# A change to a kernel

A Trainium2 kernel in Tile for eight cores. Each change is traced through the code before it is run; then its result is given, and at the end why.

## The inputs

From the reference program:

~~~python
D_MODEL = 1024
BATCH = 1
SEQ = 1024
DEPTH = 1
N_HEADS = 8
N_KV_HEADS = 2
HEAD_DIM = 64
GQA_GROUP = N_HEADS // N_KV_HEADS
ATTN_DIM = N_HEADS * HEAD_DIM
KV_DIM = N_KV_HEADS * HEAD_DIM
WINDOW = 128
ATTN_BLOCK = 128
ROT_DIM = HEAD_DIM // 4
ROPE_THETA = 500000.0
CONV_DIM = D_MODEL // 2
CONV_WIDTH = 3
SPLIT_SIZES = (ATTN_DIM, KV_DIM, KV_DIM, CONV_DIM, CONV_DIM, CONV_DIM, D_MODEL, D_MODEL)
PROJ_WIDTH = sum(SPLIT_SIZES)
SPLIT_POINTS = tuple(int(v) for v in np.cumsum(SPLIT_SIZES)[:-1])
N_GROUPS = 4
EXPERTS_PER_GROUP = 8
N_EXPERTS = N_GROUPS * EXPERTS_PER_GROUP
TOP_K = 2
D_FF_EXPERT = D_MODEL // 4
MOE_BLOCK = 128
NORM_EPS = 1e-6
MASK_VALUE = -1e30
kernel_name = "hybrid_swa_shortconv_hiermoe_encoder"
_drawn_inputs = setup_float32
def setup_float32(seed: int = 0) -> dict:
    key = jax.random.key(0)
    ks = jax.random.split(key, 20)
    f32 = jnp.float32
    def nrm(k, shape, fan_in):
        return jax.random.normal(k, shape, f32) * (fan_in ** -0.5)
    def gain(k, shape):
        return 1.0 + 0.02 * jax.random.normal(k, shape, f32)
    return {
        "x": jax.random.normal(ks[0], (BATCH, SEQ, D_MODEL), f32),
        "norm1_g": gain(ks[1], (DEPTH, D_MODEL)),
        "w_in": nrm(ks[2], (DEPTH, D_MODEL, PROJ_WIDTH), D_MODEL),
        "q_norm_g": gain(ks[3], (DEPTH, HEAD_DIM)),
        "k_norm_g": gain(ks[4], (DEPTH, HEAD_DIM)),
        "attn_sink": 0.5 * jax.random.normal(ks[5], (DEPTH, N_HEADS), f32),
        "conv_w": nrm(ks[6], (DEPTH, CONV_WIDTH, CONV_DIM), CONV_WIDTH),
        "conv_b": 0.02 * jax.random.normal(ks[7], (DEPTH, CONV_DIM), f32),
        "w_attn_proj": nrm(ks[8], (DEPTH, ATTN_DIM, D_MODEL), ATTN_DIM),
        "w_conv_proj": nrm(ks[9], (DEPTH, CONV_DIM, D_MODEL), CONV_DIM),
        "w_out": nrm(ks[10], (DEPTH, D_MODEL, D_MODEL), D_MODEL),
        "norm2_g": gain(ks[11], (DEPTH, D_MODEL)),
        "w_router_group": nrm(ks[12], (DEPTH, D_MODEL, N_GROUPS), D_MODEL),
        "b_router_group": 0.01 * jax.random.normal(ks[13], (DEPTH, N_GROUPS), f32),
        "w_router_expert": nrm(ks[14], (DEPTH, D_MODEL, N_EXPERTS), D_MODEL),
        "b_router_expert": 0.01 * jax.random.normal(ks[15], (DEPTH, N_EXPERTS), f32),
        "w_gate_e": nrm(ks[16], (DEPTH, N_EXPERTS, D_MODEL, D_FF_EXPERT), D_MODEL),
        "w_up_e": nrm(ks[17], (DEPTH, N_EXPERTS, D_MODEL, D_FF_EXPERT), D_MODEL),
        "w_down_e": nrm(ks[18], (DEPTH, N_EXPERTS, D_FF_EXPERT, D_MODEL), D_FF_EXPERT),
    }
def setup_float32(seed=0):
    import zlib
    import numpy as np
    out = dict(_drawn_inputs(seed))
    spreads = {}
    factors = {'q_norm_g': 7.428,
     'k_norm_g': 8.0,
     'attn_sink': 8.0,
     'conv_b': 3.126,
     'b_router_group': 7.681,
     'b_router_expert': 5.079}
    for name, (base, spread) in spreads.items():
        noise = np.random.default_rng([zlib.crc32(name.encode()), seed]).standard_normal(out[name].shape)
        drawn = base * np.exp(spread * noise) if base else spread * noise
        out[name] = __import__('jax').numpy.asarray(drawn.astype(out[name].dtype))
    for name, factor in factors.items():
        out[name] = (out[name] * factor).astype(out[name].dtype)
    return out
def setup_inputs():
    return {k: jnp.asarray(v).astype(jnp.bfloat16) for k, v in setup_float32(0).items()}
~~~

## The kernel

This version passes the check below. Parts that the changes do not touch are left out, as marked.

~~~python
import numpy as np
import ml_dtypes
import concourse.bass as bass
from concourse import mybir
from concourse.libnrt import ArmIdentity
from concourse.kernels.custom_comms.operand import get_peer_info
BF = mybir.dt.bfloat16
F32 = mybir.dt.float32
U32 = mybir.dt.uint32
I32 = mybir.dt.int32
ACT = mybir.ActivationFunctionType
OP = mybir.AluOpType
AX = mybir.AxisListType
G8 = [list(range(8))]
CAP = 20
CMAIN = 16
CEX = CAP - CMAIN
NEG = -1.0e30
PIECES = ((0, 256), (256, 512), (512, 768), (768, 1024))
COLS = ((0, 256), (256, 768), (768, 1024))
def input_shard_spec():
    return {}
# ... lines 23 to 53 left out
def kernel(tc, ins, outs):
# ... lines 55 to 60 left out
    CBW = cb_np.shape[2]
    pid = nc.sync.partition_id()
# ... lines 63 to 65 left out
    ):
        cbt = cp.tile([128, CBW], F32, name="cbt")
        x_own = cp.tile([128, 1024], BF, name="x_own")
# ... lines 69 to 76 left out
        rows = cp.tile([32, 128], BF, name="rows")
        vec = cp.tile([1, 136], BF, name="vec")
        vec2 = cp.tile([1, 40], BF, name="vec2")
        zz = cp.tile([128, 512], BF, name="zz")
        ones = cp.tile([1, 128], BF, name="ones")
        prm = cp.tile([128, 32], F32, name="prm")
        bc = cp.tile([128, 176], F32, name="bc")
        wr = cp.tile([128, 8, 40], BF, name="wr")
        wrg = cp.tile([128, 8, 40], BF, name="wrg")
        mhalf = cp.tile([128, 16], F32, name="mhalf")
        x1 = cp.tile([128, 1024], F32, name="x1")
        h2s = cp.tile([128, 1024], BF, name="h2s")
        ms2 = cp.tile([128, 2], F32, name="ms2")
        rs2 = cp.tile([128, 1], F32, name="rs2")
        L = cp.tile([128, 40], F32, name="L")
        onec = cp.tile([128, 1], BF, name="onec")
        wge, wue, wde = [], [], []
        chain = []
        def wload(out_, in_):
            d = nc.sync.dma_start(out=out_, in_=in_)
            if len(chain) >= 3:
                tc.add_manual_dep(d.ins, chain[-3].ins.name, mybir.DependencyInfo(mybir.DependencyClass.Sync, mybir.DependencyReason.DATA), reason="few loads in flight")
            chain.append(d)
        def load_expert(t, nm_, e):
            ge = nc.sync.snap(pid * 4 + e)
            wload(t[:], ins[nm_][0, bass.ds(ge, 1), :, :].rearrange("o (k p) n -> p (o k) n", p=128))
        for e in range(3):
            wge.append(wp.tile([128, 8, 256], BF, name=f"wge{e}"))
            wue.append(wp.tile([128, 8, 256], BF, name=f"wue{e}"))
        wap = wp.tile([128, 4, 1024], BF, name="wap")
        wcp = wp.tile([128, 4, 1024], BF, name="wcp")
        wout = wp.tile([128, 8, 1024], BF, name="wout")
        FA = [wp.tile([128, 8, hi - lo], BF, name=f"FA{lo}") for lo, hi in PIECES]
        PA = {ArmIdentity(k, n=128).logical: ArmIdentity(k, n=128).pa for k in range(128)}
        def incs(src, dst):
            return bin(get_peer_info(src, dst).peer_dma_mask).count("1")
        nc.gpsimd.memset(zz[:], 0.0)
# ... lines 114 to 118 left out
        act0 = cp.tile([128, 1], F32, name="act0")
        nc.scalar.activation(out=act0[:], in_=mhalf[:, 0:1], func=ACT.Tanh)
        with tc.sbuf_pool(name="pa", bufs=1) as ap, tc.psum_pool(name="ps", bufs=8) as pp:
            def bank(name, dtype=F32, n=512):
                return pp.tile([128, n], dtype, name=name, tag="bank")
            wq = ap.tile([128, 8, 512], BF, name="wq")
            wkv = ap.tile([128, 8, 256], BF, name="wkv")
            wcc = ap.tile([128, 8, 512], BF, name="wcc")
            wcx = ap.tile([128, 8, 512], BF, name="wcx")
            wcb = ap.tile([128, 8, 512], BF, name="wcb")
            wg4 = [ap.tile([128, 8, 512], BF, name=f"wg{n}") for n in range(4)]
            KV = [ap.tile([128, 640], BF, name=f"KV{b}") for b in range(3)]
            UE = [ap.tile([128, 4], F32, name=f"UE{b}") for b in range(2)]
            UR = [ap.tile([128, 4], F32, name=f"UR{b}") for b in range(2)]
# ... lines 133 to 137 left out
            nc.gpsimd.dma_start(out=vec[:, 64:128], in_=ins["k_norm_g"][:, :])
            nc.gpsimd.dma_start(out=vec[:, 128:136], in_=ins["attn_sink"][:, :])
            nc.scalar.dma_start(out=vec2[:, 0:4], in_=ins["b_router_group"][:, :])
            nc.scalar.dma_start(out=vec2[:, 8:40], in_=ins["b_router_expert"][:, :])
            def wload_cols(t, c0, n):
                src = w_in[0, :, c0:c0 + n].rearrange("(k p) n -> p k n", p=128)
                for kk in range(2):
                    wload(t[:, kk * 4:kk * 4 + 4, :], src[:, kk * 4:kk * 4 + 4, :])
# ... lines 146 to 162 left out
            wload(wr[:, :, 0:4], ins["w_router_group"][0].rearrange("(k p) n -> p k n", p=128))
            wload(wr[:, :, 8:40], ins["w_router_expert"][0].rearrange("(k p) n -> p k n", p=128))
            for e in range(2):
                load_expert(wge[e], "w_gate_e", e)
# ... lines 167 to 171 left out
            wm_ps = bank("wm_ps")
            def dummy(n):
                for _ in range(n):
                    nc.tensor.matmul(wm_ps[:], lhsT=zz[:, 0:128], rhs=zz[:], start=True, stop=True)
            dummy(9)
            hT = ap.tile([128, 8, 128], BF, name="hT")
            hL = ap.tile([128, 8, 128], BF, name="hL")
            junk = ap.tile([128, 1024], BF, name="junk")
            ms = ap.tile([128, 2], F32, name="ms")
            rs = ap.tile([128, 1], F32, name="rs")
            dg = ap.tile([128, 128], BF, name="dg")
            nc.scalar.activation(out=junk[:, 0:512], in_=x_own[:, 0:512], func=ACT.Square, scale=1.0 / 32, accum_out=ms[:, 0:1])
            nc.vector.scalar_tensor_tensor(out=junk[:, 512:1024], in0=x_own[:, 512:1024], scalar=1.0 / 1024, in1=x_own[:, 512:1024], op0=OP.mult, op1=OP.mult, accum_out=ms[:, 1:2])
            nc.vector.scalar_tensor_tensor(out=ms[:, 0:1], in0=ms[:, 0:1], scalar=1e-6, in1=ms[:, 1:2], op0=OP.add, op1=OP.add)
            nc.gpsimd.tensor_tensor(out=rs[:], in0=ms[:, 0:1], in1=mhalf[:, 0:1], op=OP.pow)
            pr_ps = bank("pr_ps", BF, 1024)
            nc.tensor.transpose(pr_ps[:, 0:32], rows[:], ident[0:32, 0:32])
            dummy(3)
# ... lines 190 to 198 left out
            bc_ps = bank("bc_ps")
            nc.tensor.matmul(bc_ps[:, 0:136], lhsT=ones[:], rhs=vec[:], start=True, stop=True)
            nc.vector.tensor_tensor(out=hT[:, 0:4, :], in0=hps[0][:].rearrange("p (k t) -> p k t", k=4), in1=g1[:, 0:4].unsqueeze(2).to_broadcast([128, 4, 128]), op=OP.mult)
            for k in range(4, 8):
# ... lines 203 to 208 left out
            kgt = cp.tile([128, 64], F32, name="kgt")
            qtab = cp.tile([128, 2, 16], F32, name="qtab")
            nsink = cp.tile([128, 8], F32, name="nsink")
# ... lines 212 to 217 left out
            qhl = ap.tile([128, 8, 2, 64], BF, name="qhl")
            khl = ap.tile([128, 2, 2, 2, 64], BF, name="khl")
# ... lines 220 to 228 left out
            def chan(ps, w, hf):
                for j in range(4):
                    for k in range(4 * hf, 4 * hf + 4):
                        nc.tensor.matmul(ps[:, j * 128:(j + 1) * 128], lhsT=w[:, k, j * 128:(j + 1) * 128], rhs=hT[:, k, :], start=(k == 0 and j == 0), stop=(k == 7 and j == 3))
            cc_ps = bank("cc_ps")
            chan(cc_ps, wcc, 0)
            def rope(dst, src, tab, n, nm):
                t1 = ap.tile([128, n, 16], F32, name="t1" + nm)
                t2 = ap.tile([128, n, 16], F32, name="t2" + nm)
                nc.vector.tensor_tensor(out=t2[:, :, 0:8], in0=src[:, :, 8:16], in1=tab[:, 1, 0:8].unsqueeze(1).to_broadcast([128, n, 8]), op=OP.mult)
                nc.vector.tensor_tensor(out=t2[:, :, 8:16], in0=src[:, :, 0:8], in1=tab[:, 1, 8:16].unsqueeze(1).to_broadcast([128, n, 8]), op=OP.mult)
                nc.vector.tensor_tensor(out=t1[:], in0=src[:, :, 0:16], in1=tab[:, 0].unsqueeze(1).to_broadcast([128, n, 16]), op=OP.mult)
                nc.vector.tensor_tensor(out=dst, in0=t1[:], in1=t2[:], op=OP.add)
            exch = tc.collective(replica_groups=G8, shared_outs=[KV[0][:], KV[2][:], UR[0][:], UR[1][:]], sems=2, alternate_barrier_sems=True)
            cx_ = exch.__enter__()
            def arms():
                for arm in tc.SwitchCoreId([mybir.EngineType.Pool], n=128):
                    r = arm.logical % 8
                    base = arm.logical - r
                    yield arm.pa, PA[base + (r + 1) % 8], PA[base + (r + 7) % 8]
            def send(me, dst, out_, in_, sem):
                pi = get_peer_info(me, dst)
                cx_.remote_dma(out_, in_, remote_sem=sem, pid=pi.peer_pid, routing_id=pi.peer_routing_id, dma_engine_mask=pi.peer_dma_mask)
            k3 = kv_ps[:, 0:128].rearrange("p (h d) -> p h d", h=2)
            sqk = ap.tile([128, 2, 64], F32, name="sqk")
            ssk = ap.tile([128, 2], F32, name="ssk")
            rk = ap.tile([128, 2], F32, name="rk")
            kn = ap.tile([128, 2, 64], F32, name="kn")
            q3 = q_ps[:].rearrange("p (h d) -> p h d", h=8)
            qr = ap.tile([128, 8, 16], F32, name="qr")
            sqq = ap.tile([128, 8, 64], F32, name="sqq")
            ssq = ap.tile([128, 8], F32, name="ssq")
            nrq = ap.tile([128, 8], F32, name="nrq")
            rq = ap.tile([128, 8], F32, name="rq")
            nc.scalar.activation(out=sqk[:], in_=k3, func=ACT.Square, scale=0.125)
            nc.vector.tensor_tensor(out=kn[:], in0=k3, in1=kgt[:].unsqueeze(1).to_broadcast([128, 2, 64]), op=OP.mult)
            nc.scalar.copy(out=KV[1][:, 512:640], in_=kv_ps[:, 128:256])
            nc.vector.tensor_reduce(out=ssk[:], in_=sqk[:], axis=AX.X, op=OP.add)
            nc.vector.tensor_scalar(ssk[:], ssk[:], 1e-6, None, OP.add)
            nc.gpsimd.tensor_tensor(out=rk[:], in0=ssk[:], in1=mhalf[:, 0:2], op=OP.pow)
# ... lines 269 to 283 left out
            nc.vector.tensor_tensor(out=qhl[:, :, 1, 0:16], in0=qr[:], in1=qhl[:, :, 0, 0:16], op=OP.subtract)
            nc.vector.tensor_reduce(out=ssq[:], in_=sqq[:], axis=AX.X, op=OP.add)
            nc.vector.tensor_scalar(ssq[:], ssq[:], 64e-6, None, OP.add)
            for me, nxt, prv in arms():
                send(me, nxt, KV[0][:], KV[1][:], cx_.sems[0])
                send(me, prv, KV[2][:], KV[1][:], cx_.sems[0])
                cx_.wait_inc(cx_.sems[0], incs(nxt, me) + incs(prv, me), acquire=[KV[0][:], KV[2][:]])
            nc.gpsimd.tensor_tensor(out=rq[:], in0=ssq[:], in1=mhalf[:, 0:8], op=OP.pow)
            qT = ap.tile([128, 8, 128], BF, name="qT")
# ... lines 293 to 298 left out
            cT = ap.tile([128, 4, 128], BF, name="cT")
            u = ap.tile([128, 4, 130], F32, name="u", tag="m00")
            cv = ap.tile([128, 4, 128], F32, name="cv", tag="m11")
            cxs = ap.tile([128, 512], F32, name="cxs", tag="m01")
# ... lines 303 to 309 left out
            for me, nxt, prv in arms():
                send(me, nxt, UR[0][:], UE[1][:], cx_.sems[1])
                send(me, prv, UR[1][:], UE[0][:], cx_.sems[1])
                cx_.wait_inc(cx_.sems[1], incs(nxt, me) + incs(prv, me), acquire=[UR[0][:], UR[1][:]])
            exch.__exit__(None, None, None)
            mx = ap.tile([128, 8], F32, name="mx")
            nm = ap.tile([128, 8], F32, name="nm")
            sm = ap.tile([128, 8], F32, name="sm")
            pr = ap.tile([128, 8, 384], BF, name="pr")
            pT = ap.tile([128, 8, 384], BF, name="pT")
            gps = {}
            ths = {}
            def gate_cols(i, d):
                if d == 0:
                    gps[i] = bank(f"g_ps{i}")
                for k in range(8):
                    nc.tensor.matmul(gps[i][:, d * 128:(d + 1) * 128], lhsT=wg4[i][:, k, d * 128:(d + 1) * 128], rhs=hT[:, k, :], start=(k == 0), stop=(k == 7))
            def tanh(i):
                ths[i] = ap.tile([128, 512], F32, name=f"th{i}")
                nc.scalar.activation(out=ths[i][:], in_=gps[i][:], func=ACT.Tanh, scale=0.5)
            def scores(h):
                s_ps = bank(f"s_ps{h}")
                for b in (1, 0, 2):
                    sb = slice(b * 128, (b + 1) * 128)
                    for z in range(2):
                        c0 = (2 * z + h // 4) * 128
                        nc.tensor.matmul(s_ps[:, sb], lhsT=qT[:, h, :], rhs=KV[b][:, c0:c0 + 128], start=(z == 0), stop=(z == 1 and b == 1))
                    if b != 1:
                        nc.tensor.matmul(s_ps[:, sb], lhsT=ident, rhs=mask[:, (b // 2) * 128:(b // 2 + 1) * 128], start=False, stop=True)
                nc.vector.tensor_reduce(out=mx[:, h:h + 1], in_=s_ps[:, 0:384], axis=AX.X, op=OP.max)
                nc.vector.scalar_tensor_tensor(out=nm[:, h:h + 1], in0=mx[:, h:h + 1], scalar=nrq[:, h:h + 1], in1=nsink[:, h:h + 1], op0=OP.mult, op1=OP.min)
                nc.scalar.activation(out=pr[:, h, :], in_=s_ps[:, 0:384], func=ACT.Exp, scale=rq[:, h:h + 1], bias=nm[:, h:h + 1], accum_out=sm[:, h:h + 1])
            def ptrans(h):
                pt_ps = bank(f"pt_ps{h}", BF, 1024)
                for b in range(3):
                    nc.tensor.transpose(pt_ps[:, b * 128:(b + 1) * 128], pr[:, h, b * 128:(b + 1) * 128], ident)
                if h % 2 == 0:
                    nc.vector.tensor_copy(out=pT[:, h, :], in_=pt_ps[:, 0:384])
                else:
                    nc.scalar.copy(out=pT[:, h, :], in_=pt_ps[:, 0:384])
            cb_ps = bank("cb_ps")
            fill = [(chan, cb_ps, wcb, hf) for hf in range(2)] + [(gate_cols, 0, d) for d in range(4)] + [(gate_cols, 1, d) for d in range(4)]
            def filler():
                if fill:
                    f, *ar = fill.pop(0)
                    f(*ar)
                    if f is gate_cols and ar[1] == 3:
                        tanh(ar[0])
            def taps(j):
                if j == 0:
                    nc.vector.tensor_scalar(u[:, :, 0], UR[0][:], edge[:, 0:1], None, OP.mult)
                    nc.vector.tensor_scalar(u[:, :, 129], UR[1][:], edge[:, 1:2], None, OP.mult)
                nc.scalar.activation(out=cv[:, j, :], in_=u[:, j, 0:128], func=ACT.Identity, scale=prm[:, 16 + j:17 + j], bias=prm[:, 28 + j:29 + j])
                nc.vector.scalar_tensor_tensor(out=cv[:, j, :], in0=u[:, j, 1:129], scalar=prm[:, 20 + j:21 + j], in1=cv[:, j, :], op0=OP.mult, op1=OP.add)
                nc.vector.scalar_tensor_tensor(out=cv[:, j, :], in0=u[:, j, 2:130], scalar=prm[:, 24 + j:25 + j], in1=cv[:, j, :], op0=OP.mult, op1=OP.add)
# ... lines 365 to 372 left out
            sk = ap.tile([128, 8], F32, name="sk")
            rden = ap.tile([128, 8], F32, name="rden")
# ... lines 375 to 382 left out
            at = ap.tile([128, 8, 64], BF, name="at")
# ... lines 384 to 386 left out
            aT = ap.tile([128, 4, 128], BF, name="aT")
# ... lines 388 to 396 left out
            mT = ap.tile([128, 8, 128], BF, name="mT")
            def proj(hf, n, w, src):
                p_ps = bank(f"p_ps{hf}{n}")
                for d in range(4):
                    dd = hf * 512 + d * 128
                    for k in range(4):
                        nc.tensor.matmul(p_ps[:, d * 128:(d + 1) * 128], lhsT=w[:, k, dd:dd + 128], rhs=src[:, k, :], start=(k == 0), stop=(k == 3))
                return p_ps
            def gated(hf, n, p_ps):
                mm = ap.tile([128, 512], F32, name=f"mm{n}", tag=f"m{n}{hf}")
                nc.vector.scalar_tensor_tensor(out=mm[:], in0=ths[2 * hf + n][:], scalar=1.0, in1=p_ps[:], op0=OP.add, op1=OP.mult)
                return mm
            def merge(hf, m0, m1):
                nc.vector.tensor_tensor(out=mT[:, hf * 4:hf * 4 + 4, :].rearrange("p k t -> p (k t)"), in0=m0[:], in1=m1[:], op=OP.add)
# ... lines 411 to 424 left out
            x1b = ap.tile([128, 1024], BF, name="x1b", tag="sqq")
            x1T = ap.tile([128, 8, 128], BF, name="x1T", tag="qhl")
# ... lines 427 to 439 left out
            for n in range(2):
                sl = slice(n * 512, (n + 1) * 512)
                nc.vector.scalar_tensor_tensor(out=x1[:, sl], in0=xo[n][:], scalar=0.5, in1=x_own[:, sl], op0=OP.mult, op1=OP.add)
                nc.scalar.copy(out=x1b[:, sl], in_=x1[:, sl])
                if n == 1:
                    nc.scalar.copy(out=x1T[:, 0:4, :].rearrange("p k t -> p (k t)"), in_=xt_ps[0][:, 0:512])
                nc.vector.scalar_tensor_tensor(out=junk[:, sl], in0=x1[:, sl], scalar=1.0 / 1024, in1=x1[:, sl], op0=OP.mult, op1=OP.mult, accum_out=ms2[:, n:n + 1])
                if n == 1:
                    nc.vector.scalar_tensor_tensor(out=ms2[:, 0:1], in0=ms2[:, 0:1], scalar=1e-6, in1=ms2[:, 1:2], op0=OP.add, op1=OP.add)
                    nc.gpsimd.tensor_tensor(out=rs2[:], in0=ms2[:, 0:1], in1=mhalf[:, 0:1], op=OP.pow)
                for k in range(4 * n, 4 * n + 4):
                    nc.tensor.transpose(xt_ps[n][:, (k % 4) * 128:(k % 4 + 1) * 128], x1b[:, k * 128:(k + 1) * 128], ident)
                if n == 1:
                    nc.vector.tensor_copy(out=x1T[:, 4:8, :].rearrange("p k t -> p (k t)"), in_=xt_ps[1][:, 0:512])
            for k in range(8):
                nc.tensor.matmul(l_ps[:, 0:40], lhsT=x1T[:, k, :], rhs=wrg[:, k, :], start=(k == 0), stop=(k == 7))
# ... lines 456 to 459 left out
        with tc.sbuf_pool(name="pm", bufs=1, reuse_waits="tile") as mp:
# ... lines 461 to 464 left out
            def pair(name, dtype=F32, n=512):
                return p2.tile([128, 2, n], dtype, name=name, tag="pair")
            wge.append(mp.tile([128, 8, 256], BF, name="wge3"))
            wue.append(mp.tile([128, 8, 256], BF, name="wue3"))
            wde = [mp.tile([128, 2, 1024], BF, name=f"wde{e}") for e in range(4)]
            SD = [mp.tile([128, 8, 2, 4 * CAP], BF, name=f"SD{n}") for n in range(4)]
            XR = [mp.tile([128, 8, 2, 4, CAP], BF, name=f"XR{n}") for n in range(4)]
            YX = [mp.tile([128, hi - lo], BF, name=f"YX{lo}") for lo, hi in COLS]
            XY = [mp.tile([128, hi - lo], BF, name=f"XY{lo}") for lo, hi in COLS]
            YS = [mp.tile([128, 4, hi - lo], BF, name=f"YS{lo}") for lo, hi in COLS]
            YR = [mp.tile([128, 4, hi - lo], BF, name=f"YR{lo}") for lo, hi in COLS]
            fin = [mp.tile([128, hi - lo], BF, name=f"fin{lo}") for lo, hi in PIECES]
            gt = mp.tile([128, 8], F32, name="gt")
            gi = mp.tile([128, 8], U32, name="gi")
            gf = mp.tile([128, 1], F32, name="gf")
            pen = mp.tile([128, 4], F32, name="pen")
            Lm = mp.tile([128, 32], F32, name="Lm")
            et = mp.tile([128, 8], F32, name="et")
            ei = mp.tile([128, 8], U32, name="ei")
            ef = mp.tile([128, 2], F32, name="ef")
            oh1 = mp.tile([128, 32], BF, name="oh1")
            M = mp.tile([128, 32], BF, name="M")
            posm = mp.tile([128, 32], BF, name="posm")
            P = mp.tile([128, 32, CAP], BF, name="P")
            ng = mp.tile([128, 2], F32, name="ng")
            eg = mp.tile([128, 4], F32, name="eg")
            sg = mp.tile([128, 1], F32, name="sg")
            e2 = mp.tile([128, 1], F32, name="e2")
            wts = mp.tile([128, 2], F32, name="wts")
            W1 = mp.tile([128, 32], F32, name="W1")
            W = mp.tile([128, 32], F32, name="W")
            ovm = mp.tile([128, 32], BF, name="ovm")
            ovW = mp.tile([128, 32], F32, name="ovW")
            ovc = mp.tile([128, 1], F32, name="ovc")
            ovb = mp.tile([128, 1], BF, name="ovb")
            cnt = mp.tile([1, 1], I32, name="cnt")
            PWm = mp.tile([128, 4, 8, CMAIN], BF, name="PWm")
            PWx = mp.tile([128, 4, 8, CEX], BF, name="PWx")
            CT = mp.tile([128, 5, 128], BF, name="CT")
            with tc.collective(replica_groups=G8, shared_outs=[t[:] for t in XR + XY + YR + FA], sems=11, alternate_barrier_sems=True) as cc:
                order = tc.manual_schedule(engines={mybir.EngineType.PE, mybir.EngineType.Activation, mybir.EngineType.DVE, mybir.EngineType.Pool})
                order.__enter__()
                warm_ps = p1.tile([128, 512], F32, name="warm_ps")
                def warm(gate, n):
                    nc.tensor.matmul(warm_ps[:, 0:32], lhsT=ident, rhs=gate, start=True, stop=True)
                    for _ in range(n):
                        nc.tensor.matmul(warm_ps[:], lhsT=zz[:, 0:128], rhs=zz[:], start=True, stop=True)
# ... lines 512 to 522 left out
                pos_ps = p1.tile([128, 512], F32, name="pos_ps")
# ... lines 524 to 530 left out
                def gate_weights():
                    nc.vector.tensor_scalar(ng[:, 0:1], gt[:, 0:1], -1.0, None, OP.mult)
                    nc.vector.tensor_scalar(ng[:, 1:2], et[:, 0:1], -1.0, None, OP.mult)
                    nc.scalar.activation(out=eg[:], in_=L[:, 0:4], func=ACT.Exp, bias=ng[:, 0:1], accum_out=sg[:])
                    nc.scalar.activation(out=e2[:], in_=et[:, 1:2], func=ACT.Exp, bias=ng[:, 1:2])
                    nc.vector.scalar_tensor_tensor(out=sg[:], in0=e2[:], scalar=1.0, in1=sg[:], op0=OP.add, op1=OP.mult)
                    nc.vector.reciprocal(out=wts[:, 0:1], in_=sg[:])
                    nc.vector.tensor_tensor(out=wts[:, 1:2], in0=wts[:, 0:1], in1=e2[:], op=OP.mult)
                    nc.vector.tensor_scalar(W1[:], iota32, ef[:, 1:2], wts[:, 1:2], OP.is_equal, OP.mult)
                    nc.vector.scalar_tensor_tensor(out=W[:], in0=oh1[:], scalar=wts[:, 0:1], in1=W1[:], op0=OP.mult, op1=OP.add)
                for dt in range(8):
                    d_ps = pair(f"d_ps{dt}")
                    for hh in range(2):
                        nc.tensor.matmul(d_ps[:, hh, 0:16 * CAP], lhsT=h2s[:, dt * 128:(dt + 1) * 128], rhs=P[:, hh * 16:(hh + 1) * 16, :], start=True, stop=True)
                    dst = SD[dt // 2][:, :, dt % 2, :].rearrange("p (b s) f -> p b s f", b=2)
                    src = d_ps[:, :, 0:16 * CAP].rearrange("p b (s f) -> p b s f", s=4)
                    if dt == 1:
                        nc.tensor.matmul(pos_ps[0:1, 64:65], lhsT=ovb[:], rhs=onec[:], start=True, stop=True)
                    if dt == 3:
                        nc.vector.tensor_copy(out=cnt[:], in_=pos_ps[0:1, 64:65])
                    if dt % 2 == 0:
                        nc.vector.tensor_scalar(dst, src, g2[:, dt:dt + 1], None, OP.mult)
                    else:
                        nc.scalar.activation(out=dst, in_=src, func=ACT.Copy, scale=g2[:, dt:dt + 1])
                winc = []
                for n in range(4):
                    winc.append(cc.remote_dma_broadcast_einops(
                        XR[n][:].rearrange("p r d e s -> p r (d e s)"), SD[n][:].rearrange("p r d f -> p r (d f)"),
                        remote_sem=cc.sems[n], rearrange="R p S f -> S p R f"))
# ... lines 560 to 563 left out
                with tc.If(n_over > 0):
                    gate_weights()
                    nc.vector.tensor_tensor(out=ovW[:], in0=ovm[:], in1=W[:], op=OP.mult)
                    h2T = mp.tile([128, 8, 128], BF, name="h2T")
                    ht_ps = p2.tile([128, 2, 1024], BF, name="ht_ps", tag="pair")
# ... lines 569 to 572 left out
                    fw = [mp.tile([128, 8, 256], BF, name=f"fw{i}") for i in range(2)]
                    fd = mp.tile([128, 2, 1024], BF, name="fd")
                    fth = mp.tile([128, 256], F32, name="fth")
                    fhid = mp.tile([128, 2, 128], BF, name="fhid")
                    fov = mp.tile([128, 1], F32, name="fov")
# ... lines 578 to 595 left out
                order.__enter__()
                cc.wait_inc(cc.sems[0], winc[0], acquire=[XR[0][:]])
                for t, nm_, e in [(wge[3], "w_gate_e", 3), (wue[3], "w_up_e", 3)] + [(wde[e], "w_down_e", e) for e in range(4)]:
                    nc.vector.tensor_copy(out=t[:, 0, 0:1], in_=XR[0][:, 0, 0, 0, 0:1])
# ... lines 600 to 603 left out
                for n in range(1, 4):
                    cc.wait_inc(cc.sems[n], winc[n], acquire=[XR[n][:]])
                for PWt, lo, n in ((PWm, 0, CMAIN), (PWx, CMAIN, CEX)):
                    nc.gpsimd.tensor_tensor(out=PWt[:].rearrange("p e c s -> p c e s"), in0=P[:, :, lo:lo + n].rearrange("p (c e) s -> p c e s", c=8),
# ... lines 608 to 612 left out
                def one(name, dtype=F32, n=512):
                    return p3.tile([128, n], dtype, name=name, tag="one")
                hids, hidx = [], []
                gus = {}
                def gate_up(e, z, dts):
                    if (e, z) not in gus:
                        gus[e, z] = one(f"gu{e}{z}")
                    wt = (wge, wue)[z][e]
                    for f in range(2):
                        for dt in dts:
                            nc.tensor.matmul(gus[e, z][:, f * 8 * CAP:(f + 1) * 8 * CAP], lhsT=wt[:, dt, f * 128:(f + 1) * 128], rhs=XR[dt // 2][:, :, dt % 2, e, :], start=(dt == 0 and f == 0), stop=(dt == 7 and f == 1))
                for n in range(3):
                    for e in range(2):
                        for z in range(2):
                            gate_up(e, z, (2 * n, 2 * n + 1))
                for e in range(4):
                    for z in range(2):
                        gate_up(e, z, (6, 7) if e < 2 else range(8))
                    gu = [gus[e, z] for z in range(2)]
                    th = mp.tile([128, 16 * CAP], F32, name="the", bufs=2)
                    nc.scalar.activation(out=th[:], in_=gu[0][:, 0:16 * CAP], func=ACT.Tanh, scale=0.5)
                    vv = mp.tile([128, 16 * CAP], F32, name="vve", bufs=2)
                    nc.vector.scalar_tensor_tensor(out=vv[:], in0=th[:], scalar=1.0, in1=gu[1][:, 0:16 * CAP], op0=OP.add, op1=OP.mult)
                    hm = mp.tile([128, 2, 8 * CMAIN], BF, name=f"hid{e}")
                    hx = mp.tile([128, 2, 8 * CEX], BF, name=f"hidx{e}")
# ... lines 638 to 649 left out
                banks = {}
                def down(n, e, evac=None):
                    lo, hi = COLS[n]
                    w = hi - lo
                    per = 512 // w
                    if (n, e // per) not in banks:
                        banks[n, e // per] = one(f"y_ps{n}{e}")
                    y_ps = banks[n, e // per]
                    c = (e % per) * w
                    for f in range(2):
                        nc.tensor.matmul(y_ps[:, c:c + w], lhsT=hids[e][:, f, :], rhs=wde[e][:, f, lo:hi], start=(f == 0), stop=(f == 1))
                    dst = YS[n][:, e // per * per:e // per * per + per, :].rearrange("p e d -> p (e d)")
                    if evac == "v":
                        nc.vector.tensor_copy(out=dst, in_=y_ps[:])
                    elif evac == "s":
                        nc.scalar.copy(out=dst, in_=y_ps[:])
                def down_extra(n, evac):
                    lo, hi = COLS[n]
                    w = hi - lo
                    y_ps = one(f"y_ps{n}x")
                    for e in range(4):
                        for f in range(2):
                            nc.tensor.matmul(y_ps[32 * e:32 * e + 32, 0:w], lhsT=hidx[e][:, f, :], rhs=wde[e][:, f, lo:hi], start=(f == 0), stop=(f == 1), tile_position=(0, 32 * e))
                    if evac == "v":
                        nc.vector.tensor_copy(out=YX[n][:], in_=y_ps[:, 0:w])
                    else:
                        nc.scalar.copy(out=YX[n][:], in_=y_ps[:, 0:w])
                def send_main(n, e0, e1):
                    return cc.remote_dma_broadcast_einops(YR[n][:, e0:e1, :].rearrange("p e d -> p (e d)"), YS[n][:, e0:e1, :].rearrange("p e d -> p (e d)"),
                                                          remote_sem=cc.sems[4 + n], rearrange="R (S a) d -> S (R a) d", sizes={"a": CMAIN})
                def send_extra(n):
                    return cc.remote_dma_broadcast_einops(XY[n][:], YX[n][:], remote_sem=cc.sems[4 + n], rearrange="R (e S s) d -> S (e R s) d", sizes={"e": 4, "s": CEX})
                def combine(g):
                    lo, hi = PIECES[g]
                    n = (0, 1, 1, 2)[g]
                    c0 = lo - COLS[n][0]
                    w = hi - lo
                    f_ps = one(f"f_ps{g}")
                    for t in range(4):
                        nc.tensor.matmul(f_ps[:, 0:w], lhsT=CT[:, t, :], rhs=YR[n][:, t, c0:c0 + w], start=(t == 0), stop=False)
                    nc.tensor.matmul(f_ps[:, 0:w], lhsT=CT[:, 4, :], rhs=XY[n][:, c0:c0 + w], start=False, stop=True)
                    nc.vector.tensor_tensor(out=fin[g][:], in0=f_ps[:, 0:w], in1=x1[:, lo:hi], op=OP.add)
                def gather(sends, waits):
                    for arm in tc.SwitchCoreId([mybir.EngineType.Pool], n=128):
                        r = arm.logical % 8
                        root = arm.logical - r
                        pi = get_peer_info(arm.pa, PA[root])
                        for f in sends:
                            if callable(f):
                                f()
                            else:
                                cc.remote_dma(FA[f][:, r, :], fin[f][:], remote_sem=cc.sems[7 + f], pid=pi.peer_pid, routing_id=pi.peer_routing_id, dma_engine_mask=pi.peer_dma_mask)
                        if r == 0:
                            total = sum(incs(PA[root + q], arm.pa) for q in range(8))
                            for w in waits:
                                cc.wait_inc(cc.sems[7 + w], total, acquire=[FA[w][:]])
# ... lines 706 to 728 left out
                for n, y in enumerate((y0, y1)):
                    cc.wait_inc(cc.sems[4 + n], y, acquire=[YR[n][:], XY[n][:]])
# ... lines 731 to 735 left out
                cc.wait_inc(cc.sems[6], y2, acquire=[YR[2][:], XY[2][:]])
# ... lines 737 to 746 left out
~~~

## The check

Each version is built for the chip and then run in the instruction-level simulator with its race detector on. The run must end, and the outputs must be finite and agree with the reference within bounds. A version can fail by a data race, a semaphore race, a deadlock, NaN or inf, wrong values, a read of memory that it has not written, or a refusal by the build. The simulator fills memory that was never written with NaN and refuses most reads of bytes that still belong to an earlier tile. Tile gives a tile its slot at its first write; tiles of one tag take their slots in the order in which the code first writes them, while other ready work may be reordered; a deadlock over slots is found when the kernel is built. The race detector takes semaphore waits and drains, with what follows from them, as order. Queue order serves between TensorE's matmuls and transposes, except in the row-tile case below; on another engine it does not order a compute instruction's write after an earlier compute instruction's read, whatever the distance. It also counts as data races, when nothing orders them, two engines on one PSUM bank and 32-partition quadrant, reads included; two matmuls from different row tiles of one tiling mode into one bank and quadrant; and two Pool instructions in which different Q7 cores both read or both write the same 16 partitions, the cores being counted from each operand's start partition. A wait on an engine's compute instruction covers its earlier compute instructions. Most reads of SBUF or PSUM bytes last written under another tensor's name are refused, padding included.

## Change 1, to the kernel above

~~~diff
--- before.py
+++ after.py
@@ -137,8 +137,6 @@
             nc.scalar.dma_start(out=vec[:, 0:64], in_=ins["q_norm_g"][:, :])
             nc.gpsimd.dma_start(out=vec[:, 64:128], in_=ins["k_norm_g"][:, :])
             nc.gpsimd.dma_start(out=vec[:, 128:136], in_=ins["attn_sink"][:, :])
-            nc.scalar.dma_start(out=vec2[:, 0:4], in_=ins["b_router_group"][:, :])
-            nc.scalar.dma_start(out=vec2[:, 8:40], in_=ins["b_router_expert"][:, :])
             def wload_cols(t, c0, n):
                 src = w_in[0, :, c0:c0 + n].rearrange("(k p) n -> p k n", p=128)
                 for kk in range(2):
@@ -162,6 +160,8 @@
                     wload(wout[:, kk * 4:kk * 4 + 4, n * 512:(n + 1) * 512], ins["w_out"][0, kk * 512:(kk + 1) * 512, n * 512:(n + 1) * 512].rearrange("(k p) n -> p k n", p=128))
             wload(wr[:, :, 0:4], ins["w_router_group"][0].rearrange("(k p) n -> p k n", p=128))
             wload(wr[:, :, 8:40], ins["w_router_expert"][0].rearrange("(k p) n -> p k n", p=128))
+            nc.sync.dma_start(out=vec2[:, 0:4], in_=ins["b_router_group"][:, :])
+            nc.sync.dma_start(out=vec2[:, 8:40], in_=ins["b_router_expert"][:, :])
             for e in range(2):
                 load_expert(wge[e], "w_gate_e", e)
                 load_expert(wue[e], "w_up_e", e)
@@ -173,7 +173,7 @@
             def dummy(n):
                 for _ in range(n):
                     nc.tensor.matmul(wm_ps[:], lhsT=zz[:, 0:128], rhs=zz[:], start=True, stop=True)
-            dummy(9)
+            dummy(10)
             hT = ap.tile([128, 8, 128], BF, name="hT")
             hL = ap.tile([128, 8, 128], BF, name="hL")
             junk = ap.tile([128, 1024], BF, name="junk")
@@ -182,11 +182,11 @@
             dg = ap.tile([128, 128], BF, name="dg")
             nc.scalar.activation(out=junk[:, 0:512], in_=x_own[:, 0:512], func=ACT.Square, scale=1.0 / 32, accum_out=ms[:, 0:1])
             nc.vector.scalar_tensor_tensor(out=junk[:, 512:1024], in0=x_own[:, 512:1024], scalar=1.0 / 1024, in1=x_own[:, 512:1024], op0=OP.mult, op1=OP.mult, accum_out=ms[:, 1:2])
-            nc.vector.scalar_tensor_tensor(out=ms[:, 0:1], in0=ms[:, 0:1], scalar=1e-6, in1=ms[:, 1:2], op0=OP.add, op1=OP.add)
-            nc.gpsimd.tensor_tensor(out=rs[:], in0=ms[:, 0:1], in1=mhalf[:, 0:1], op=OP.pow)
+            nc.vector.tensor_scalar(ms[:, 1:2], ms[:, 1:2], 1e-6, None, OP.add)
+            nc.gpsimd.tensor_scalar(rs[:], ms[:, 0:1], ms[:, 1:2], -0.5, OP.add, OP.pow)
             pr_ps = bank("pr_ps", BF, 1024)
             nc.tensor.transpose(pr_ps[:, 0:32], rows[:], ident[0:32, 0:32])
-            dummy(3)
+            dummy(4)
             nc.vector.tensor_copy(out=prm[:], in_=pr_ps[:, 0:32])
             g1 = prm[:, 0:8]
             g2 = prm[:, 8:16]
@@ -198,6 +198,7 @@
                 nc.tensor.matmul(hps[k // 4][:, (k % 4) * 128:(k % 4 + 1) * 128], lhsT=x_own[:, k * 128:(k + 1) * 128], rhs=dg[:], start=True, stop=True)
             bc_ps = bank("bc_ps")
             nc.tensor.matmul(bc_ps[:, 0:136], lhsT=ones[:], rhs=vec[:], start=True, stop=True)
+            dummy(1)
             nc.vector.tensor_tensor(out=hT[:, 0:4, :], in0=hps[0][:].rearrange("p (k t) -> p k t", k=4), in1=g1[:, 0:4].unsqueeze(2).to_broadcast([128, 4, 128]), op=OP.mult)
             for k in range(4, 8):
                 nc.scalar.activation(out=hT[:, k, :], in_=hps[1][:, (k - 4) * 128:(k - 3) * 128], func=ACT.Copy, scale=g1[:, k:k + 1])
@@ -264,8 +265,7 @@
             nc.vector.tensor_tensor(out=kn[:], in0=k3, in1=kgt[:].unsqueeze(1).to_broadcast([128, 2, 64]), op=OP.mult)
             nc.scalar.copy(out=KV[1][:, 512:640], in_=kv_ps[:, 128:256])
             nc.vector.tensor_reduce(out=ssk[:], in_=sqk[:], axis=AX.X, op=OP.add)
-            nc.vector.tensor_scalar(ssk[:], ssk[:], 1e-6, None, OP.add)
-            nc.gpsimd.tensor_tensor(out=rk[:], in0=ssk[:], in1=mhalf[:, 0:2], op=OP.pow)
+            nc.gpsimd.tensor_scalar(rk[:], ssk[:], 1e-6, -0.5, OP.add, OP.pow)
             rope(kn[:, :, 0:16], kn, ropet, 2, "k")
             nc.scalar.activation(out=sqq[:], in_=q3, func=ACT.Square)
             nc.scalar.copy(out=qhl[:, :, 0, 16:64], in_=q3[:, :, 16:64])
@@ -283,12 +283,11 @@
             nc.vector.tensor_tensor(out=qhl[:, :, 1, 16:64], in0=q3[:, :, 16:64], in1=qhl[:, :, 0, 16:64], op=OP.subtract)
             nc.vector.tensor_tensor(out=qhl[:, :, 1, 0:16], in0=qr[:], in1=qhl[:, :, 0, 0:16], op=OP.subtract)
             nc.vector.tensor_reduce(out=ssq[:], in_=sqq[:], axis=AX.X, op=OP.add)
-            nc.vector.tensor_scalar(ssq[:], ssq[:], 64e-6, None, OP.add)
             for me, nxt, prv in arms():
                 send(me, nxt, KV[0][:], KV[1][:], cx_.sems[0])
                 send(me, prv, KV[2][:], KV[1][:], cx_.sems[0])
                 cx_.wait_inc(cx_.sems[0], incs(nxt, me) + incs(prv, me), acquire=[KV[0][:], KV[2][:]])
-            nc.gpsimd.tensor_tensor(out=rq[:], in0=ssq[:], in1=mhalf[:, 0:8], op=OP.pow)
+            nc.gpsimd.tensor_scalar(rq[:], ssq[:], 64e-6, -0.5, OP.add, OP.pow)
             qT = ap.tile([128, 8, 128], BF, name="qT")
             qt_ps = bank("qt_ps", BF, 1024)
             for h in range(8):
@@ -439,17 +438,16 @@
             nc.gpsimd.tensor_tensor(out=wrg[:], in0=wr[:], in1=g2.unsqueeze(2).to_broadcast([128, 8, 40]), op=OP.mult)
             for n in range(2):
                 sl = slice(n * 512, (n + 1) * 512)
+                nc.vector.scalar_tensor_tensor(out=x1b[:, sl], in0=xo[n][:], scalar=0.5, in1=x_own[:, sl], op0=OP.mult, op1=OP.add)
                 nc.vector.scalar_tensor_tensor(out=x1[:, sl], in0=xo[n][:], scalar=0.5, in1=x_own[:, sl], op0=OP.mult, op1=OP.add)
-                nc.scalar.copy(out=x1b[:, sl], in_=x1[:, sl])
-                if n == 1:
-                    nc.scalar.copy(out=x1T[:, 0:4, :].rearrange("p k t -> p (k t)"), in_=xt_ps[0][:, 0:512])
-                nc.vector.scalar_tensor_tensor(out=junk[:, sl], in0=x1[:, sl], scalar=1.0 / 1024, in1=x1[:, sl], op0=OP.mult, op1=OP.mult, accum_out=ms2[:, n:n + 1])
-                if n == 1:
-                    nc.vector.scalar_tensor_tensor(out=ms2[:, 0:1], in0=ms2[:, 0:1], scalar=1e-6, in1=ms2[:, 1:2], op0=OP.add, op1=OP.add)
-                    nc.gpsimd.tensor_tensor(out=rs2[:], in0=ms2[:, 0:1], in1=mhalf[:, 0:1], op=OP.pow)
+                nc.scalar.activation(out=junk[:, sl], in_=x1b[:, sl], func=ACT.Square, scale=1.0 / 32, accum_out=ms2[:, n:n + 1])
                 for k in range(4 * n, 4 * n + 4):
                     nc.tensor.transpose(xt_ps[n][:, (k % 4) * 128:(k % 4 + 1) * 128], x1b[:, k * 128:(k + 1) * 128], ident)
-                if n == 1:
+                if n == 0:
+                    nc.scalar.copy(out=x1T[:, 0:4, :].rearrange("p k t -> p (k t)"), in_=xt_ps[0][:, 0:512])
+                    nc.gpsimd.tensor_scalar(ms2[:, 0:1], ms2[:, 0:1], 1e-6, None, OP.add)
+                else:
+                    nc.gpsimd.tensor_scalar(rs2[:], ms2[:, 0:1], ms2[:, 1:2], -0.5, OP.add, OP.pow)
                     nc.vector.tensor_copy(out=x1T[:, 4:8, :].rearrange("p k t -> p (k t)"), in_=xt_ps[1][:, 0:512])
             for k in range(8):
                 nc.tensor.matmul(l_ps[:, 0:40], lhsT=x1T[:, k, :], rhs=wrg[:, k, :], start=(k == 0), stop=(k == 7))
@@ -467,8 +465,10 @@
             wge.append(mp.tile([128, 8, 256], BF, name="wge3"))
             wue.append(mp.tile([128, 8, 256], BF, name="wue3"))
             wde = [mp.tile([128, 2, 1024], BF, name=f"wde{e}") for e in range(4)]
-            SD = [mp.tile([128, 8, 2, 4 * CAP], BF, name=f"SD{n}") for n in range(4)]
-            XR = [mp.tile([128, 8, 2, 4, CAP], BF, name=f"XR{n}") for n in range(4)]
+            DTS = ((0,), (1,), (2, 3), (4, 5), (6, 7))
+            SD = [mp.tile([128, 8, len(d), 4 * CAP], BF, name=f"SD{n}") for n, d in enumerate(DTS)]
+            XR = [mp.tile([128, 8, len(d), 4, CAP], BF, name=f"XR{n}") for n, d in enumerate(DTS)]
+            where = {dt: (n, j) for n, d in enumerate(DTS) for j, dt in enumerate(d)}
             YX = [mp.tile([128, hi - lo], BF, name=f"YX{lo}") for lo, hi in COLS]
             XY = [mp.tile([128, hi - lo], BF, name=f"XY{lo}") for lo, hi in COLS]
             YS = [mp.tile([128, 4, hi - lo], BF, name=f"YS{lo}") for lo, hi in COLS]
@@ -501,7 +501,7 @@
             PWm = mp.tile([128, 4, 8, CMAIN], BF, name="PWm")
             PWx = mp.tile([128, 4, 8, CEX], BF, name="PWx")
             CT = mp.tile([128, 5, 128], BF, name="CT")
-            with tc.collective(replica_groups=G8, shared_outs=[t[:] for t in XR + XY + YR + FA], sems=11, alternate_barrier_sems=True) as cc:
+            with tc.collective(replica_groups=G8, shared_outs=[t[:] for t in XR + XY + YR + FA], sems=12, alternate_barrier_sems=True) as cc:
                 order = tc.manual_schedule(engines={mybir.EngineType.PE, mybir.EngineType.Activation, mybir.EngineType.DVE, mybir.EngineType.Pool})
                 order.__enter__()
                 warm_ps = p1.tile([128, 512], F32, name="warm_ps")
@@ -542,18 +542,17 @@
                     d_ps = pair(f"d_ps{dt}")
                     for hh in range(2):
                         nc.tensor.matmul(d_ps[:, hh, 0:16 * CAP], lhsT=h2s[:, dt * 128:(dt + 1) * 128], rhs=P[:, hh * 16:(hh + 1) * 16, :], start=True, stop=True)
-                    dst = SD[dt // 2][:, :, dt % 2, :].rearrange("p (b s) f -> p b s f", b=2)
+                    n, j = where[dt]
+                    dst = SD[n][:, :, j, :].rearrange("p (b s) f -> p b s f", b=2)
                     src = d_ps[:, :, 0:16 * CAP].rearrange("p b (s f) -> p b s f", s=4)
-                    if dt == 1:
+                    if dt == 2:
                         nc.tensor.matmul(pos_ps[0:1, 64:65], lhsT=ovb[:], rhs=onec[:], start=True, stop=True)
-                    if dt == 3:
+                    if dt == 4:
                         nc.vector.tensor_copy(out=cnt[:], in_=pos_ps[0:1, 64:65])
-                    if dt % 2 == 0:
-                        nc.vector.tensor_scalar(dst, src, g2[:, dt:dt + 1], None, OP.mult)
-                    else:
-                        nc.scalar.activation(out=dst, in_=src, func=ACT.Copy, scale=g2[:, dt:dt + 1])
+                    nc.vector.tensor_scalar(dst[:, 0], src[:, 0], g2[:, dt:dt + 1], None, OP.mult)
+                    nc.scalar.activation(out=dst[:, 1], in_=src[:, 1], func=ACT.Copy, scale=g2[:, dt:dt + 1])
                 winc = []
-                for n in range(4):
+                for n in range(len(DTS)):
                     winc.append(cc.remote_dma_broadcast_einops(
                         XR[n][:].rearrange("p r d e s -> p r (d e s)"), SD[n][:].rearrange("p r d f -> p r (d f)"),
                         remote_sem=cc.sems[n], rearrange="R p S f -> S p R f"))
@@ -601,7 +600,7 @@
                 gate_weights()
                 for _ in range(3):
                     nc.tensor.matmul(warm_ps[:], lhsT=zz[:, 0:128], rhs=zz[:], start=True, stop=True)
-                for n in range(1, 4):
+                for n in range(1, len(DTS)):
                     cc.wait_inc(cc.sems[n], winc[n], acquire=[XR[n][:]])
                 for PWt, lo, n in ((PWm, 0, CMAIN), (PWx, CMAIN, CEX)):
                     nc.gpsimd.tensor_tensor(out=PWt[:].rearrange("p e c s -> p c e s"), in0=P[:, :, lo:lo + n].rearrange("p (c e) s -> p c e s", c=8),
@@ -620,14 +619,14 @@
                     wt = (wge, wue)[z][e]
                     for f in range(2):
                         for dt in dts:
-                            nc.tensor.matmul(gus[e, z][:, f * 8 * CAP:(f + 1) * 8 * CAP], lhsT=wt[:, dt, f * 128:(f + 1) * 128], rhs=XR[dt // 2][:, :, dt % 2, e, :], start=(dt == 0 and f == 0), stop=(dt == 7 and f == 1))
-                for n in range(3):
+                            nc.tensor.matmul(gus[e, z][:, f * 8 * CAP:(f + 1) * 8 * CAP], lhsT=wt[:, dt, f * 128:(f + 1) * 128], rhs=XR[where[dt][0]][:, :, where[dt][1], e, :], start=(dt == 0 and f == 0), stop=(dt == 7 and f == 1))
+                for d in DTS[:-1]:
                     for e in range(2):
                         for z in range(2):
-                            gate_up(e, z, (2 * n, 2 * n + 1))
+                            gate_up(e, z, d)
                 for e in range(4):
                     for z in range(2):
-                        gate_up(e, z, (6, 7) if e < 2 else range(8))
+                        gate_up(e, z, DTS[-1] if e < 2 else range(8))
                     gu = [gus[e, z] for z in range(2)]
                     th = mp.tile([128, 16 * CAP], F32, name="the", bufs=2)
                     nc.scalar.activation(out=th[:], in_=gu[0][:, 0:16 * CAP], func=ACT.Tanh, scale=0.5)
@@ -676,9 +675,9 @@
                         nc.scalar.copy(out=YX[n][:], in_=y_ps[:, 0:w])
                 def send_main(n, e0, e1):
                     return cc.remote_dma_broadcast_einops(YR[n][:, e0:e1, :].rearrange("p e d -> p (e d)"), YS[n][:, e0:e1, :].rearrange("p e d -> p (e d)"),
-                                                          remote_sem=cc.sems[4 + n], rearrange="R (S a) d -> S (R a) d", sizes={"a": CMAIN})
+                                                          remote_sem=cc.sems[5 + n], rearrange="R (S a) d -> S (R a) d", sizes={"a": CMAIN})
                 def send_extra(n):
-                    return cc.remote_dma_broadcast_einops(XY[n][:], YX[n][:], remote_sem=cc.sems[4 + n], rearrange="R (e S s) d -> S (e R s) d", sizes={"e": 4, "s": CEX})
+                    return cc.remote_dma_broadcast_einops(XY[n][:], YX[n][:], remote_sem=cc.sems[5 + n], rearrange="R (e S s) d -> S (e R s) d", sizes={"e": 4, "s": CEX})
                 def combine(g):
                     lo, hi = PIECES[g]
                     n = (0, 1, 1, 2)[g]
@@ -698,11 +697,11 @@
                             if callable(f):
                                 f()
                             else:
-                                cc.remote_dma(FA[f][:, r, :], fin[f][:], remote_sem=cc.sems[7 + f], pid=pi.peer_pid, routing_id=pi.peer_routing_id, dma_engine_mask=pi.peer_dma_mask)
+                                cc.remote_dma(FA[f][:, r, :], fin[f][:], remote_sem=cc.sems[8 + f], pid=pi.peer_pid, routing_id=pi.peer_routing_id, dma_engine_mask=pi.peer_dma_mask)
                         if r == 0:
                             total = sum(incs(PA[root + q], arm.pa) for q in range(8))
                             for w in waits:
-                                cc.wait_inc(cc.sems[7 + w], total, acquire=[FA[w][:]])
+                                cc.wait_inc(cc.sems[8 + w], total, acquire=[FA[w][:]])
                 wt_ps = one("wt_ps")
                 down(0, 0)
                 down(0, 1, "s")
@@ -727,13 +726,13 @@
                 down(2, 3, "s")
                 y2 += y0 // 2
                 for n, y in enumerate((y0, y1)):
-                    cc.wait_inc(cc.sems[4 + n], y, acquire=[YR[n][:], XY[n][:]])
+                    cc.wait_inc(cc.sems[5 + n], y, acquire=[YR[n][:], XY[n][:]])
                 combine(0)
                 for _ in range(3):
                     nc.tensor.matmul(wt_ps[:], lhsT=zz[:, 0:128], rhs=zz[:], start=True, stop=True)
                 combine(1)
                 gather([lambda: send_main(2, 0, 4), 0, 1], [])
-                cc.wait_inc(cc.sems[6], y2, acquire=[YR[2][:], XY[2][:]])
+                cc.wait_inc(cc.sems[7], y2, acquire=[YR[2][:], XY[2][:]])
                 combine(2)
                 combine(3)
                 gather([2, 3], [0, 1, 2, 3])
~~~

### Trace

1. Hunks in the diff's order.
 - The two router-bias loads into `vec2` leave the scalar queue for the sync queue, after the `wr` loads.
 - `dummy(9)` becomes `dummy(10)`, `dummy(3)` becomes `dummy(4)`, and a `dummy(1)` follows the `bc_ps` matmul. All write `wm_ps`, one slot of the 8-deep tag `bank`.
 - `rs`, `rk` and `rq` are made by Pool `tensor_scalar` with add then pow. The DVE adds on `ssk` and `ssq` disappear.
 - In the x1 block, `x1b` is written by DVE from `xo[n]`. ACT squares `x1b` into `junk` and `ms2`, Pool forms `rs2`, and the first `x1T` copy moves to n=0.
 - `SD` and `XR` become five tiles following `DTS`, and `where` maps dt to (tile, j). `sems` goes from 11 to 12.
 - The evacuation of `d_ps` is split by half between DVE and ACT. The `ovb` matmul moves to dt 2 and the `cnt` copy to dt 4.
 - The send, wait and `gate_up` loops run over `DTS`. Semaphore bases 4, 6 and 7 become 5, 7 and 8.

2. `vec2`: is any read placed before the new writes? The loads write columns 0:4 and 8:40. The printed broadcast matmul uses `rhs=vec[:]`, not `vec2`. The consumer of `vec2` is left out, as is any fill of columns 4:8. Everything up to the new place is loading; the first TensorE instruction printed there, `dummy`, comes later, so a matmul that reads `vec2` is traced after both writes. The plain sync DMAs are not in `chain`, so `chain[-3]` still names wloads. They are traced behind wloads whose added waits are on earlier wloads, which cannot form a cycle.

3. `dummy(1)`: does the extra write to `wm_ps` exhaust the eight banks? Printed banks alive by then are `wm_ps`, `pr_ps`, two `hps` and `bc_ps`, which is five. The extra matmul reads only `zz`, so it waits for nothing later. It writes its own bank with `start=True`, and no engine reads that bank in the printed lines.

4. `rs`: ACT writes `ms[:, 0:1]`, DVE writes `ms[:, 1:2]` and then adds 1e-6 to it in place. Pool then computes (ms0 + ms1 + 1e-6)^-0.5. The operands are SBUF F32 `[128,1]`, with no PSUM on Pool. Pow already runs on Pool in the `tensor_tensor` form; the Trainium skill does not say that the pointer-scalar form is refused. The ordering across three engines comes from Tile's tracked accesses to `ms`.

5. `rk` and `rq`: Is an epsilon lost? The DVE adds 1e-6 and 64e-6 are now the first scalars of the Pool ops, and -0.5 is the second, so the values agree. `ssk` and `ssq` are complete after `tensor_reduce`. Removing the DVE add removes a link, but Pool's read now depends directly on the reduce. Lines between could read `ssk`; they are left out. Every Pool operand starts at partition 0, so core k meets only its own 16 partitions.

6. The x1 block at n=0. DVE writes `x1b[:, 0:512]` from PSUM `xo[0]` and SBUF `x_own`: one PSUM input, bf16 SBUF output. A second, identical op writes `x1` in F32. ACT squares `x1b` with scale 1/32, so the sum carries 1/1024, into F32 `ms2[:, 0:1]`. PE transposes columns 0..3 into `xt_ps[0]`; ACT copies that to `x1T[:, 0:4]`; Pool adds 1e-6 to `ms2[:, 0:1]`.
 At n=1, ACT writes `ms2[:, 1:2]`, PE fills `xt_ps[1]`, Pool computes (ms2_0 + ms2_1)^-0.5, and DVE copies `x1T[:, 4:8]`. Both columns are written before the read, and the epsilon enters once.

7. Does slot reuse break there? `x1b` has tag `sqq`: 8·64·4 = 2048 bytes against 1024·2 = 2048. Its first write moves from ACT to DVE. `sqq`'s printed reader is the `ssq` reduce, long earlier. `x1T` takes tag `qhl`: 8·2·64·2 = 2048 bytes, and again 2048. Its first write is earlier by one trip, still after the `qhl` uses in code. Neither wait points forward.

8. Does the norm from bf16 `x1b` change values? Rounding errors of each element are a few parts in a thousand and average out over 1024 squares. `rs2` is a common factor per token, and the logits already come from `x1b`. The shift is far smaller than bf16 output rounding.

9. `SD`/`XR` space: before, 4·8·2·80·2 = 10240 bytes each. After, 1280 + 1280 + 3·2560 = 10240. No growth.
 `where` gives 0→(0,0), 1→(1,0), 2→(2,0), 3→(2,1), 4→(3,0), 7→(4,1). For dt=0, `SD[0][:, :, 0, :]` is [128,8,80], rearranged to [128,2,4,80], and `src` is [128,2,4,80]. For dt=7, `SD[4][:, :, 1, :]` is the same shape.

10. Splitting the evacuation: do DVE and ACT meet in one bank? `d_ps` is [128,2,512] F32, thus 2048 bytes per half and one bank each. `src[:, 0]` is the first bank and `src[:, 1]` the second. Per the Trainium skill's PSUM page, different banks may be read at once. Destinations are destination ranks 0..3 and 4..7, disjoint bytes. The slot of tag `pair` is released after both readers.

11. `ovb` matmul at dt 2 and `cnt` at dt 4: in the manual order PE's write still precedes DVE's read in code, and the read is still before the send loop and the If. `start=True` on `pos_ps` clears bits, not data. The producers of `ovb` are left out but were already earlier than dt 1.

12. Semaphores: XR uses 0..4, the main and extra sends use 5+n = 5..7, and the gathers use 8+f = 8..11. That is twelve, matching `sems=12`. Waits printed: sem 0, then 1..4, then 5 and 6 with y0 and y1, then 7 with y2, then 8..11. No pair shares an index, and `winc` has five entries. Do hidden lines index `cc.sems` directly? They are left out; the printed main and extra sends and the gathers all go through the shifted helpers.

13. Do the sends have matching shapes? For n=0, `XR[0]` becomes [128,8,80] and `SD[0]` [128,8,80]. For n=2 both are [128,8,160]. `"R p S f -> S p R f"` fits both. A 160-byte run costs speed only, by the DMA page's line-rate rule.

14. `gate_up`: e=0, z=0 first gets dts (0,): f=0 dt=0 with start, then f=1 dt=0 without. The start cleared the whole bank, so f=1 columns 160..319 overwrite. Then (1,), (2,3) and (4,5) accumulate, and `DTS[-1]` = (6,7) ends with stop at dt 7, f 1. For e=2 and 3, `range(8)` goes through `where`, giving eight dts each once. Each (e, z) has its own bank, so no start clears another group. The `XR` reads follow the acquires of waits 0..4.

15. Names: `n, j = where[dt]` overwrites outer `n`, but the next loop sets it anew. The helper functions take `n` as a parameter. `XR[0][:, 0, 0, 0, 0:1]` remains in range with a middle dimension of 1.

16. Weighing: no fault was established. The riskiest new access is the concurrent PSUM read of `d_ps` by two engines, closed by the two-bank shape `[128, 2, n]` with n=512 and the split on that dimension. Next is the semaphore renumbering, closed by `sems=12` and the shifted bases. What remains is the Pool scalar form and the unseen lines. The forecast is that it passes.

Verdict before the run: it passes the check (chance of passing: 84 in 100).

### Result

The version was refused by the build.

~~~text
AssertionError: tensor_scalar on nc.gpsimd: op0=add and op1=pow must each be one of bypass, add, subtract, mult, max, min, is_equal, is_gt, is_ge, is_le, is_lt, the Pool engine's TENSOR_SCALAR op set (neuron-cc: NCC_IXCG966 "Instruction engine check failed (Pool)"; a bit-vector op pair is a Vector-engine-only form there, NCC_IBIR766). not_equal and the bit-vector ops run on nc.vector.tensor_scalar; divide, pow, mod and abs_max on neither engine's tensor_scalar
~~~

## Trying a fix

The message refuses `op1=pow` in a Pool `tensor_scalar`: pow is outside the listed operations, and it says pow runs on neither engine's `tensor_scalar`. `op0=add` is allowed. Change 1 wrote this pair in four lines, for `rs`, `rk`, `rq` and `rs2`; the build stops at one, likely the first traced, `rs`, and the others carry the same slip. The removed lines took the power with Pool `tensor_tensor` against `mhalf`. A repair has to keep each sum and its epsilon, and can take the power in that form. Each line therefore becomes two Pool instructions: an add into the result tile, then `tensor_tensor` pow in place with `mhalf`, likely -0.5 throughout, cut to 1, 2, 8 and 1 columns of its 16. This keeps the epsilon adds of `rk` and `rq` off DVE, as the change wanted; moving pow to DVE would be refused too.

~~~diff
--- before.py
+++ after.py
@@ -184,5 +184,6 @@
             nc.vector.scalar_tensor_tensor(out=junk[:, 512:1024], in0=x_own[:, 512:1024], scalar=1.0 / 1024, in1=x_own[:, 512:1024], op0=OP.mult, op1=OP.mult, accum_out=ms[:, 1:2])
             nc.vector.tensor_scalar(ms[:, 1:2], ms[:, 1:2], 1e-6, None, OP.add)
-            nc.gpsimd.tensor_scalar(rs[:], ms[:, 0:1], ms[:, 1:2], -0.5, OP.add, OP.pow)
+            nc.gpsimd.tensor_tensor(out=rs[:], in0=ms[:, 0:1], in1=ms[:, 1:2], op=OP.add)
+            nc.gpsimd.tensor_tensor(out=rs[:], in0=rs[:], in1=mhalf[:, 0:1], op=OP.pow)
             pr_ps = bank("pr_ps", BF, 1024)
             nc.tensor.transpose(pr_ps[:, 0:32], rows[:], ident[0:32, 0:32])
@@ -266,5 +267,6 @@
             nc.scalar.copy(out=KV[1][:, 512:640], in_=kv_ps[:, 128:256])
             nc.vector.tensor_reduce(out=ssk[:], in_=sqk[:], axis=AX.X, op=OP.add)
-            nc.gpsimd.tensor_scalar(rk[:], ssk[:], 1e-6, -0.5, OP.add, OP.pow)
+            nc.gpsimd.tensor_scalar(rk[:], ssk[:], 1e-6, None, OP.add)
+            nc.gpsimd.tensor_tensor(out=rk[:], in0=rk[:], in1=mhalf[:, 0:2], op=OP.pow)
             rope(kn[:, :, 0:16], kn, ropet, 2, "k")
             nc.scalar.activation(out=sqq[:], in_=q3, func=ACT.Square)
@@ -288,5 +290,6 @@
                 send(me, prv, KV[2][:], KV[1][:], cx_.sems[0])
                 cx_.wait_inc(cx_.sems[0], incs(nxt, me) + incs(prv, me), acquire=[KV[0][:], KV[2][:]])
-            nc.gpsimd.tensor_scalar(rq[:], ssq[:], 64e-6, -0.5, OP.add, OP.pow)
+            nc.gpsimd.tensor_scalar(rq[:], ssq[:], 64e-6, None, OP.add)
+            nc.gpsimd.tensor_tensor(out=rq[:], in0=rq[:], in1=mhalf[:, 0:8], op=OP.pow)
             qT = ap.tile([128, 8, 128], BF, name="qT")
             qt_ps = bank("qt_ps", BF, 1024)
@@ -448,5 +451,6 @@
                     nc.gpsimd.tensor_scalar(ms2[:, 0:1], ms2[:, 0:1], 1e-6, None, OP.add)
                 else:
-                    nc.gpsimd.tensor_scalar(rs2[:], ms2[:, 0:1], ms2[:, 1:2], -0.5, OP.add, OP.pow)
+                    nc.gpsimd.tensor_tensor(out=rs2[:], in0=ms2[:, 0:1], in1=ms2[:, 1:2], op=OP.add)
+                    nc.gpsimd.tensor_tensor(out=rs2[:], in0=rs2[:], in1=mhalf[:, 0:1], op=OP.pow)
                     nc.vector.tensor_copy(out=x1T[:, 4:8, :].rearrange("p k t -> p (k t)"), in_=xt_ps[1][:, 0:512])
             for k in range(8):
~~~

No `tensor_scalar` with pow is left in the printed lines, and every power uses the form that passed before. The new in-place pairs start at partition 0 in each operand, and Tile orders the pow after the add. No tile or semaphore is added. The remaining risk is a fault that the early refusal hid: the five `XR` tiles, the twelve semaphores, the split `d_ps` evacuation or a left-out line. That risk is moderate, and a pass is more likely. Chance of passing: 82 in 100.

The patched version passed the check.

The run confirms that the four pairs build and pass together; none was tested alone, and the patched version was not run on a chip. For the check, the patch cures the fault and gives up only the fold of add and power into one Pool instruction. "moving pow to DVE would be refused too" goes beyond the message, which rules out DVE's `tensor_scalar` only. The fill of `mhalf` was guessed from left-out lines.

## Why change 1 failed

The rule that decides comes from the message: the legality of an operation belongs to engine and instruction together, so a power that Pool takes in one instruction may be refused in another. Before the change the printed lines were protected because each power went through `nc.gpsimd.tensor_tensor(..., in1=mhalf[...], op=OP.pow)`, with the exponent read from a tile and the epsilon added beforehand by DVE.

On a chip. The build refuses this version, so no program exists and nothing reaches a chip.

The trace in hindsight. The clause of step 4 "Pow already runs on Pool in the `tensor_tensor` form" is true, but the step went wrong in what it drew from it: it carried legality over to `tensor_scalar` and took the absence of a known refusal as support. Step 5 then checked epsilon, order and partitions for `rk` and `rq` but not the pair add, pow, and step 6 passed over `rs2` in the same way.

The printed code gave a warning rather than proof: in its printed lines the passing kernel raises to a power only through `tensor_tensor` with the tile `mhalf`, and it spent a separate DVE add before `rk` and `rq` where one `tensor_scalar` would have seemed to do. The operation set itself is printed only in the message. Step 16 did name "the Pool scalar form" as remaining, yet ranked it behind the PSUM split. The patched version passed with that split and the twelve semaphores of step 12 unchanged.

To carry over. When a change puts an operation into `tensor_scalar`, check each of op0 and op1 against that instruction's own set for the engine that runs it; pow passes on Pool as `tensor_tensor` and is refused as `tensor_scalar` on both `nc.gpsimd` and `nc.vector`.
